# A change to a kernel

A Trainium2 kernel in raw Bass. Each change is traced through the code before it is run; then its result is given, and at the end why.

## The inputs

From the reference program:

~~~python
D_MODEL = 1024
BATCH = 1
SEQ = 256
DEPTH = 2
DEC_BATCH = 8
DEC_SEQ = 1
PAST_LEN = 1024
PAGE_SIZE = 128
GM_GROUPS = 4
GM_GROUP_DIM = D_MODEL // 16
W_A = GM_GROUPS * GM_GROUP_DIM
GM_CHUNK = 128
MLA_HEADS = 4
MLA_NOPE = 64
MLA_ROPE = 32
MLA_V = 64
MLA_Q_RANK = D_MODEL // 4
MLA_KV_RANK = D_MODEL // 8
W_B = MLA_HEADS * MLA_V
MLA_SCALE = (MLA_NOPE + MLA_ROPE) ** -0.5
ROPE_THETA = 10000.0
Q_BLOCK = 128
GDN_HEADS = 4
GDN_DK = 64
GDN_DV = 64
W_C = GDN_HEADS * GDN_DV
QKV_DIM = GDN_HEADS * (2 * GDN_DK + GDN_DV)
CONV_W = 4
GDN_CHUNK = 64
MEM_TOKENS = 256
MEM_HEADS = 4
MEM_DIM = 64
W_M = MEM_HEADS * MEM_DIM
N_BRANCH = 4
BR_WIDTH = 256
N_GROUPS = 4
EXPERTS_PER_GROUP = 8
N_EXPERTS = N_GROUPS * EXPERTS_PER_GROUP
TOP_K = 2
D_EXPERT = D_MODEL // 4
EPS = 1e-6
IN_SPLITS = (2 * W_A, MLA_Q_RANK, MLA_KV_RANK, MLA_ROPE, QKV_DIM, W_C, GDN_HEADS, GDN_HEADS, W_M, N_BRANCH * D_MODEL)
IN_DIM = sum(IN_SPLITS)
~~~

The reference program's inputs, by name, type and shape:

~~~text
x_prompt: float32 [1, 256, 1024]
mem_prompt: float32 [1, 256, 1024]
x_sample: float32 [8, 1, 1024]
cache_mla_ckv: float32 [2, 80, 128, 128]
cache_mla_kr: float32 [2, 80, 128, 32]
cache_mem_k: float32 [2, 8, 256, 4, 64]
cache_mem_v: float32 [2, 8, 256, 4, 64]
state_gdn: float32 [2, 8, 4, 64, 64]
state_conv: float32 [2, 8, 3, 768]
page_table: int32 [8, 8]
norm1_g: float32 [2, 1024]
w_in: float32 [2, 1024, 6312]
gm_norm_g: float32 [2, 256]
gm_ws: float32 [2, 4, 128, 128]
gm_b: float32 [2, 4, 128]
mla_cq_g: float32 [2, 256]
mla_w_uq: float32 [2, 256, 4, 96]
mla_qn_g: float32 [2, 64]
mla_qr_g: float32 [2, 32]
mla_ckv_g: float32 [2, 128]
mla_kr_g: float32 [2, 32]
mla_w_uk: float32 [2, 128, 4, 64]
mla_kn_g: float32 [2, 64]
mla_w_uv: float32 [2, 128, 4, 64]
gdn_conv_w: float32 [2, 4, 768]
gdn_a_log: float32 [2, 4]
gdn_dt_bias: float32 [2, 4]
gdn_out_g: float32 [2, 64]
mem_norm_g: float32 [2, 1024]
mem_w_kv: float32 [2, 1024, 512]
mem_qn_g: float32 [2, 64]
mem_kn_g: float32 [2, 64]
w_branch: float32 [2, 4, 256, 1024]
w_out: float32 [2, 1024, 1024]
norm2_g: float32 [2, 1024]
moe_wg: float32 [2, 1024, 4]
moe_bg: float32 [2, 4]
moe_we: float32 [2, 1024, 32]
moe_be: float32 [2, 32]
moe_w_gate: float32 [2, 32, 1024, 256]
moe_w_up: float32 [2, 32, 1024, 256]
moe_w_down: float32 [2, 32, 256, 1024]
~~~

## The kernel

This version passes the check below. Parts that the changes do not touch are left out, as marked.

~~~python
from contextlib import ExitStack
import numpy as np
import concourse.bass as bass
from concourse import mybir
F32 = mybir.dt.float32
F32R = mybir.dt.float32r
I32 = mybir.dt.int32
U32 = mybir.dt.uint32
ALU = mybir.AluOpType
ACT = mybir.ActivationFunctionType
AX = mybir.AxisListType
P = 128
D_MODEL = 1024
KT = D_MODEL // P
DEPTH = 2
NP_TOK = 256
NS_TOK = 8
T = NP_TOK + NS_TOK
CHUNKS = ((0, P), (P, P), (NP_TOK, NS_TOK))
H = 4
HD = 64
ROPE = 32
QK = HD + ROPE
RANK = 128
PAGES = 8
SUB = 16
NPG = NS_TOK * PAGES
POOL = 80
MEM = 256
EPS = 1e-6
# ... lines 31 to 38 left out
RING, SPILL_RING = 7, 2
EARLY = 3
assert SPILL % 4 == 0 and NS_TOK <= W
# ... lines 42 to 44 left out
def quad_order():
    order = []
    for v in range(BASE):
# ... lines 48 to 50 left out
        order.append(("base", v))
# ... lines 52 to 56 left out
RANK_OF = {quad: r for r, quad in enumerate(ORDER)}
def pieces():
    order = []
    for v in range(BASE):
        for j in range(4):
            order.append((RANK_OF["base", v], j))
# ... lines 63 to 65 left out
        order += [(RANK_OF["base", v], 4), (RANK_OF["base", v], 5)]
    return order
PIECES = pieces()
GROUPS = ((0, 1), (2, 3), (4, 5), (6, 7), (8, 9), (10,), (11,))
GROUP_OF = {v: g for g, members in enumerate(GROUPS) for v in members}
MERGES = {(2, 0): 0, (3, 0): 1, (4, 0): 2, (5, 1): 3, (6, 2): 4, (7, 0): 5}
ONE_HOTS = {(1, 1): ("base", 1), (2, 2): ("spill", 1), (3, 2): ("base", 2), (4, 2): ("base", 3)}
GATHERS = (("base", 0), ("spill", 0), ("base", 1), ("spill", 1), ("base", 2), ("base", 3))
def plan():
    home, loads, last, uses = {}, [], {}, {}
    seen = {"base": 0, "spill": 0}
    for at, (v, j) in enumerate(PIECES):
# ... lines 78 to 80 left out
        if kind == "spill":
            slot = RING - SPILL_RING + n % SPILL_RING
        else:
            slot = n if n < RING else (n - RING) % (RING - SPILL_RING)
        uses[slot] = uses.get(slot, 0) + 1
        home[v, j] = (slot, uses[slot])
        loads.append((last.get(slot, 0), at, v, j, slot))
        last[slot] = at + 1
    return home, [(v, j, slot, release) for release, at, v, j, slot in sorted(loads)]
HOME, LOADS = plan()
MLA_SCALE = QK ** -0.5
MEM_SCALE = HD ** -0.5
TM_V, TM_CKV, TM_KR, TM_BETA, TM_ALPHA, TM_W = 0, 256, 384, 416, 420, 424
FM_U, FM_CQ, FM_QKV, FM_ZG, FM_MQ, FM_N = 0, 2, 4, 10, 12, 14
# ... lines 95 to 101 stand in the diff
    _at += _n
CONST_W = _at
VEC_COLS = dict(g1=8, cq_g=2, conv=24, gdn_g=1, mq_g=1, memn_g=8, g2=8, ws0=2, b0=2, kn_g=1)
VEC_AT, _at = {}, 0
for _name, _n in VEC_COLS.items():
# ... lines 107 to 116 left out
def constants():
    c = np.zeros((P, CONST_W), np.float32)
    p = np.arange(P)
    def put(name, a):
        a = np.asarray(a, np.float32).reshape(-1, CONST_COLS[name])
        c[:a.shape[0], CONST_AT[name]:CONST_AT[name] + CONST_COLS[name]] = a
    put("ident", np.eye(P))
    put("tri", p[:, None] <= p[None, :])
    put("blk", p[:, None] // HD == p[None, :] // HD)
    lev = [(p[:, None] // (2 << k) == p[None, :] // (2 << k)) & (p[:, None] // (1 << k) % 2 == 0)
           & (p[None, :] // (1 << k) % 2 == 1) for k in range(7)]
    put("lev", np.stack(lev, 1))
    put("causal", np.where(p[None, :] <= p[:, None], 0.0, NEG))
    half = ROPE // 2
# ... lines 131 to 133 left out
    put("rope", np.stack([np.cos(ang), np.sin(ang)], 2))
    n = np.arange(NS_TOK)
    nh_n, nh_h = np.arange(32) // H, np.arange(32) % H
    put("m832", np.broadcast_to(n[:, None] == nh_n[None, :], (P, NS_TOK, 32)))
    put("sel832", n[:, None] == nh_n[None, :])
    put("selrow", nh_n[:, None] == n[None, :])
    put("qr", (4 * np.arange(2)[None, :, None] + (p // ROPE)[:, None, None]) == nh_n[None, None, :])
    put("hsel", nh_h[:, None] == np.arange(H)[None, :])
    gn, gh, gv = p // 16, p // 4 % 4, p % 4
    put("selg", (n[:, None, None] == gn) & (np.arange(H)[None, :, None] == gh))
    put("mv", gv[:, None] == np.arange(4))
    put("m16", (gh[:, None, None] == np.arange(H)[None, :, None]) & (gv[:, None, None] == np.arange(4)))
    put("seln", gn[:, None] == n)
# ... lines 147 to 152 stand in the diff
    put("base", np.broadcast_to(P * np.arange(12), (P, 12)))
    put("twice", (p[:NS_TOK, None] == p[None, :]) | (p[:NS_TOK, None] + 32 == p[None, :]))
    put("outside", np.where((p < NS_TOK) | ((p >= 32) & (p < 32 + NS_TOK)), 0, -1))
    t = np.arange(2)
    put("mq", (n[None, :, None, None] == nh_n) & (2 * t[None, None, :, None] + (p // HD)[:, None, None, None]
                                                  == nh_h))
    return c
def build(nc, A):
    with ExitStack() as top:
# ... lines 162 to 168 left out
        xT = alloc(top, "xT", [P, KT, T])
        hT = alloc(top, "hT", [P, KT, T])
        tm = alloc(top, "tm", [P, 3, TM_W])
        cst = alloc(top, "cst", [P, CONST_W])
        ones = alloc(top, "ones", [P, P])
        epsc = alloc(top, "epsc", [P, 1])
        idf = alloc(top, "idf", [P, NS_TOK])
        vec = alloc(top, "vec", [P, VEC_W])
        row = alloc(top, "row", [P, ROW_W])
        bank = [top.enter_context(nc.psum_tensor(f"bank{i}", [P, 512], F32)) for i in range(8)]
        def C(name, *dims):
            a = cst[:, CONST_AT[name]:CONST_AT[name] + CONST_COLS[name]]
            if len(dims) == 2:
                return a.rearrange("p (a b) -> p a b", a=dims[0])
            if len(dims) == 3:
                return a.rearrange("p (a b c) -> p a b c", a=dims[0], b=dims[1])
            return a
# ... lines 186 to 191 left out
        class Phase:
            def __init__(self, name):
                self.name, self.ctx, self.sems, self.count = name, ExitStack(), {}, {}
            def sb(self, name, shape, dt=F32):
                return alloc(self.ctx, f"{self.name}_{name}", shape, dt)
            def sem(self, name):
                if name not in self.sems:
                    self.sems[name] = self.ctx.enter_context(
                        nc.semaphore(unique(f"{self.name}_{name}"), num=FIRST_SEM + len(self.sems)))
                return self.sems[name]
# ... lines 202 to 210 left out
        def stepper(ph, eng, default):
            count = {}
            def step(ins, name=default, wait=True):
                count[name] = count.get(name, 0) + 1
                ins.then_inc(ph.sem(name), 1)
                if wait:
                    eng.wait_ge(ph.sem(name), count[name])
# ... lines 218 to 253 stand in the diff
    return engine.tensor_tensor(low, x, high.bitcast(F32), ALU.subtract)
def multiply_split(pe, out, weights, x, start=True, stop=True):
    (wh, wl), (xh, xl) = weights, x
    pe.matmul(out, wh, xh, start=start, stop=False)
    pe.matmul(out, wh, xl, start=False, stop=False)
    return pe.matmul(out, wl, xh, start=False, stop=stop)
def project(nc, A, E, l, F):
    xT, hT, zT, tm, brT, ones, bank, C, V, R = (
        E[k] for k in ("xT", "hT", "zT", "tm", "brT", "ones", "bank", "C", "V", "R"))
    MIX_AT = 4
    with E["Phase"]("proj") as ph:
        S = ph.sem
        sq = ph.sb("sq", [P, KT, T])
        rstd = ph.sb("rstd", [P, T])
        wtm = ph.sb("wtm", [P, KT, TM_W])
        wfm = [ph.sb(f"wfm{i}", [P, KT, P]) for i in range(2)]
        wsp = [[ph.sb(f"wsp{i}{part}", [P, KT, P], F32R) for part in range(2)] for i in range(2)]
        hsp = [ph.sb(f"hsp{part}", [P, KT, T], F32R) for part in range(2)]
        uT = ph.sb("uT", [P, 2, T])
        gv = ph.sb("gv", [P, 3, 256])
        gsq = ph.sb("gsq", [P, 3, 256])
        ss = ph.sb("ss", [P, 3])
# ... lines 276 to 289 stand in the diff
            with sp.Fori(1, FM_N // 2) as t:
                for i in range(2):
                    tile = A["w_fm"][l, 2 * t + i]
                    sp.wait_ge(S(f"w{i}_split"), t)
                    sp.dma_start(wfm[i][:], tile).then_inc(S(f"wfm{i}_loaded"), 16)
            for i in range(2):
                gate_load(sp, S, A, l, F, i, i)
            for i in range(2):
                sp.wait_ge(S(f"gw{i}_loaded"), 16)
            sp.wait_ge(S("v_ready"), 2)
            sp.dma_start(A["o_gv"][l], gv[0:NS_TOK, 2, :]).then_inc(S("v_stored"), 16)
            sp.wait_ge(S("v_stored"), 16)
        @ph.b.vector
# ... lines 303 to 311 stand in the diff
            dve.wait_ge(S("rstd_ready"), 1)
            dve.wait_ge(S("vec_loaded"), 16)
            for k in range(KT):
                nc.vector.scalar_tensor_tensor(hT[:, k, :], xT[:, k, :], V("g1", k), rstd[:], ALU.mult,
                                               ALU.mult).then_inc(S("h_ready"), 1)
            dve.wait_ge(S("h_ready"), KT)
            for i in range(2):
                ks = slice(half * i, half * i + half)
                high_part(nc, hsp[0][:, ks], hT[:, ks]).then_inc(S("h_high"), 1)
            for i in range(2):
                ks = slice(half * i, half * i + half)
                dve.wait_ge(S("h_high"), i + 1)
                low_part(nc.vector, hsp[1][:, ks], hT[:, ks], hsp[0][:, ks]).then_inc(S("h_split"), 1)
            def split(t):
                for i in range(2):
                    if not isinstance(t, int) or t > 0:
                        dve.wait_ge(S(f"fm{i}_done"), t)
                    dve.wait_ge(S(f"wfm{i}_loaded"), 16 * t + 16)
                    high_part(nc, wsp[i][0][:], wfm[i][:]).then_inc(S(f"w{i}_high"), 1)
                    dve.wait_ge(S(f"w{i}_high"), t + 1)
# ... lines 332 to 337 stand in the diff
            step(nc.vector.tensor_reduce(ss[:], gsq[:], AX.X, ALU.add), "ss_ready", wait=False)
            split(1)
            split(2)
            dve.wait_ge(S("vroot_ready"), 1)
# ... lines 342 to 354 left out
            for a in range(2):
                step(nc.vector.tensor_scalar(mixed[:, a, NP_TOK:T], bank[0][:, NS_TOK * a:NS_TOK * a + NS_TOK],
                                             V("ws0", a), V("b0", a), ALU.mult, ALU.add))
            dve.wait_ge(S("u_ready"), 1)
            step(tt(brT[:, 0:2, :], mixed[:], uT[:], ALU.mult))
            with dve.Fori(MIX_AT + 1, FM_N // 2) as t:
# ... lines 361 to 378 stand in the diff
                                        [h[:, k, :] for h in hsp], start=k == 0, stop=k == KT - 1)
                mm.then_inc(S(f"fm{i}_done"), 1)
            def pair(t):
                for i in range(2):
                    pe.wait_ge(S(f"w{i}_split"), t + 1)
                    pe.wait_ge(S(f"fm{i}_copied"), t)
                    tile(i)
            pe.wait_ge(S("h_split"), 2)
# ... lines 387 to 392 stand in the diff
            pe.wait_ge(S("ws_ready"), 1)
            for c in range(2):
                for g in range(H):
                    o = HD * (g % 2)
# ... lines 397 to 399 left out
            for a in range(2):
                mm = pe.transpose(bank[0][:, NS_TOK * a:NS_TOK * a + NS_TOK], gv[0:NS_TOK, 2, P * a:P * a + P],
                                  C("ident")[0:NS_TOK, 0:NS_TOK])
            mm.then_inc(S("vT_done"), 1)
            with pe.Fori(MIX_AT, FM_N // 2) as t:
# ... lines 405 to 416 stand in the diff
                for i in range(2):
                    act.wait_ge(S(f"fm{i}_done"), t + 1)
                    nc.scalar.copy(zT[:, 2 * t + i, :] if isinstance(t, int)
                                   else zT[:, bass.ds(2 * t + i, 1), :].squeeze(1), bank[4 + i][:, 0:T])\
                        .then_inc(S(f"fm{i}_copied"), 1)
            pair(0)
            for i in range(2):
                act.wait_ge(S(f"fm{i}_copied"), 1)
            nc.scalar.activation(uT[:], zT[:, FM_U:FM_U + 2, :], ACT.Gelu).then_inc(S("u_ready"), 1)
            pair(1)
            act.wait_ge(S("ss_ready"), 1)
            nc.scalar.activation(ss[:], ss[:], ACT.Sqrt, bias=E["epsc"][:], scale=1.0 / 256)\
                .then_inc(S("vroot_ready"), 1)
            with act.Fori(2, FM_N // 2) as t:
                pair(t)
MLA_TILES, GDN_TILES = 8, 16
def gate_load(sp, S, A, l, F, slot, tile, used=None):
# ... lines 434 to 436 left out
    sp.dma_start(F["wf"][slot][:], src).then_inc(S(f"gw{slot}_loaded"), 16)
def gate_multiply(pe, S, E, F, slot, loads, to, copied=None):
    if not isinstance(loads, int) or loads:
        pe.wait_ge(S(f"gw{slot}_loaded"), 16 * loads)
    if copied is not None:
        pe.wait_ge(S("gate_copied"), copied)
    for k in range(KT):
        mm = pe.matmul(E["bank"][to][:, 0:T], F["wf"][slot][:, k, :], E["hT"][:, k, :], start=k == 0,
                       stop=k == KT - 1)
    mm.then_inc(S("gate_done"), 1)
def gate_copy(nc, act, S, E, F, r, of):
# ... lines 448 to 450 left out
    nc.scalar.copy(dst, E["bank"][of][:, 0:T]).then_inc(S("gate_copied"), 1)
def memory(nc, A, E, l, F):
    zT, brT, bank, C, V, R, ones = (E[k] for k in ("zT", "brT", "bank", "C", "V", "R", "ones"))
    with E["Phase"]("mem") as ph:
        S = ph.sem
# ... lines 456 to 474 left out
        pblk = ph.sb("pblk", [P, 2, NS_TOK, 32])
        outs = ph.sb("outs", [32, H, HD])
        ckT = ph.sb("ckT", [P, NS_TOK, 2, MEM])
        cv = ph.sb("cv", [P, NS_TOK, 2, 256])
        @ph.b.sync
        def _(sp):
            q0 = MLA_TILES + GDN_TILES
            sp.dma_start(wkv[:], A["w_kv"][l]).then_inc(S("wkv_loaded"), 16)
            for r in range(2, GATE_TILES - q0):
                gate_load(sp, S, A, l, F, r % 2, q0 + r, used=r - 1)
                if r == 3:
                    sp.dma_start(ckT[:], A["memkT"][l]).then_inc(S("ck_loaded"), 16)
                if r == 5:
                    sp.dma_start(cv[:], A["memv"][l]).then_inc(S("cv_loaded"), 16)
            sp.wait_ge(S("kv_ready"), 1)
            for i in range(2):
                sp.dma_start(A["o_mem"][l, :, i], kv[:, :, 256 * i:256 * i + 256]).then_inc(S("kv_stored"), 16)
            for i in range(2):
                sp.dma_start(F["wbr"][i][:], A["w_br"][l, i]).then_inc(S("wbr_loaded"), 16)
            sp.wait_ge(S("wbr_loaded"), 32)
            sp.wait_ge(S("kv_stored"), 32)
        @ph.b.tensor
        def _(pe):
# ... lines 498 to 500 left out
            for k in range(KT):
                mm = pe.matmul(bank[0][:, 0:MEM], ones[:], sq[:, k, :], start=k == 0, stop=k == KT - 1)
# ... lines 503 to 575 left out
            for t in range(2):
                mm = pe.matmul(bank[t][:, 0:NS_TOK], outs[:, 2 * t:2 * t + 2, :].rearrange("p a b -> p (a b)"),
# ... lines 578 to 580 left out
        def _(act):
            def gates(*tiles):
                for r in tiles:
                    gate_copy(nc, act, S, E, F, r, 4 if r == 6 else 6 if r == 7 else 6 + r % 2)
            gates(0, 1)
            act.wait_ge(S("memss_done"), 1)
            nc.scalar.activation(rstd[:], bank[0][:, 0:MEM], ACT.Sqrt, bias=E["epsc"][:], scale=1.0 / D_MODEL)\
                .then_inc(S("root_ready"), 1)
            act.wait_ge(S("qss_done"), 1)
            for t in range(2):
                nc.scalar.activation(qsq[:, t, :], bank[1 + t][:, 0:T], ACT.Sqrt, bias=E["epsc"][:],
                                     scale=1.0 / HD).then_inc(S("qroot_ready"), 1)
            gates(2, 3, 4, 5)
            act.wait_ge(S("kss_ready"), 1)
            nc.scalar.activation(kss[:], kss[:], ACT.Sqrt, bias=E["epsc"][:], scale=1.0 / HD)\
                .then_inc(S("kroot_ready"), 1)
            act.wait_ge(S("shift_s"), 1)
            nc.scalar.activation(scs[:], scs[:], ACT.Exp, scale=MEM_SCALE).then_inc(S("exps_done"), 1)
            act.wait_ge(S("sc_copied"), 4)
            nc.scalar.activation(sc[:], sc[:], ACT.Exp, scale=MEM_SCALE).then_inc(S("exp_done"), 1)
            gates(6, 7)
            for i in range(4):
                c, half = i // 2, i % 2
                act.wait_ge(S("pT_done"), i + 1)
                nc.scalar.copy(pT[:, half, :, P * c:P * c + P], bank[i][:].rearrange("p (h t) -> p h t", h=H))\
                    .then_inc(S("pT_copied"), 1)
        @ph.b.vector
        def _(dve):
# ... lines 609 to 669 left out
            for half in range(2):
                last = nc.vector.tensor_tensor(pblk[:, half], C("m832", NS_TOK, 32),
                                               psT[:, half].unsqueeze(1).to_broadcast([P, NS_TOK, 32]), ALU.mult)
# ... lines 673 to 684 left out
            for t in range(2):
                step(nc.vector.tensor_copy(brT[:, 6 + t, NP_TOK:T], bank[t][:, 0:NS_TOK]))
def mla(nc, A, E, l, F):
    with ExitStack() as both:
        sb = lambda name, shape, dt=F32: E["alloc"](both, f"mla_{name}", shape, dt)
        B = dict(
# ... lines 691 to 695 left out
            ck=sb("ck", [P, NS_TOK, PAGES * RANK]),
            kr=sb("kr", [P, NS_TOK, PAGES * ROPE]),
            krp=sb("krp", [P, 2, PAGES, 4 * ROPE]),
            ids=sb("ids", [P, NS_TOK], U32))
        mla_prompt(nc, A, E, l, B, F)
        mla_decode(nc, A, E, l, B, F)
def rotate(step, nc, x, cos, sin, tmp, name="dve_step"):
    half = ROPE // 2
# ... lines 704 to 708 left out
def mla_prompt(nc, A, E, l, B, F):
    zT, tm, bank, C, V, R, ones = (E[k] for k in ("zT", "tm", "bank", "C", "V", "R", "ones"))
    q, kc, ckvn, latT, wuk = (B[k] for k in ("q", "kc", "ckvn", "latT", "wuk"))
    with E["Phase"]("mlap") as ph:
        S = ph.sem
# ... lines 714 to 732 left out
        def _(sp):
            sp.dma_start(wuq[:], A["w_uq"][l]).then_inc(S("wuq_loaded"), 16)
            sp.dma_start(wuk[:], A["w_uk"][l]).then_inc(S("wuk_loaded"), 16)
            for r in range(2, MLA_TILES):
                gate_load(sp, S, A, l, F, r % 2, r, used=r - 1)
            sp.wait_ge(S("latent_ready"), 2)
            sp.dma_start(A["o_ckv"][l], ckvn[:]).then_inc(S("latent_stored"), 16)
            sp.dma_start(A["o_kr"][l], krn[:]).then_inc(S("latent_stored"), 16)
            sp.wait_ge(S("latent_stored"), 32)
        @ph.b.gpsimd
        def _(pool):
            pool.wait_ge(S("ids_ready"), 1)
            for n in range(NS_TOK):
                rows = bass.IndirectOffsetOnAxis(ap=B["ids"][:, n:n + 1], axis=0)
                pool.indirect_dma_start(B["ck"][:, n, :], None, A["ckv"], rows).then_inc(E["ck_loaded"], 16)
                pool.indirect_dma_start(B["kr"][:, n, :], None, A["kr"], rows).then_inc(E["kr_loaded"], 16)
            pool.wait_ge(E["kr_loaded"], 16 * NS_TOK * (l + 1))
            pool.sem_inc(S("kr_here"), 1)
            pool.wait_ge(S("kr_here"), 1)
            for g in range(2):
                nc.gpsimd.tensor_copy(B["krp"][:, g].rearrange("p i (j d) -> p i j d", j=4),
                                      B["kr"][:, 4 * g:4 * g + 4, :].rearrange("p j (i d) -> p i j d", i=PAGES))\
                    .then_inc(S("krp_ready"), 1)
            pool.wait_ge(S("krp_ready"), 2)
            pool.wait_ge(E["ck_loaded"], 16 * NS_TOK * (l + 1))
        @ph.b.tensor
        def _(pe):
# ... lines 760 to 833 left out
        def _(act):
# ... lines 835 to 847 left out
            nc.scalar.copy(ckvT[:], bank[4][:, 0:T]).then_inc(S("ckvT_ready"), 1)
            act.wait_ge(S("zeroed"), 2)
            for c, (t0, n) in enumerate(CHUNKS):
                act.wait_ge(S("q_done"), c + 1)
                nc.scalar.copy(q[0:n, c, :], bank[1 + c][0:n, 0:H * QK]).then_inc(S("q_ready"), 1)
# ... lines 853 to 881 left out
            nc.scalar.copy(pT0[:, 0, :], bank[7][:]).then_inc(S("pT_ready"), 1)
            for s in range(2):
                act.wait_ge(S("pT_done"), s + 2)
                nc.scalar.copy(pT1[:, s, :], bank[s][:]).then_inc(S("pT_ready"), 1)
# ... lines 886 to 890 left out
        def _(dve):
            step = E["stepper"](ph, dve, "dve_step")
            tt, red = nc.vector.tensor_tensor, nc.vector.tensor_reduce
            idf = E["idf"]
            step(nc.vector.tensor_copy(B["ids"][:], idf[:]), "ids_ready")
            step(nc.vector.tensor_scalar(idf[:], idf[:], float(POOL * SUB), None, ALU.add), wait=False)
# ... lines 897 to 973 left out
def mla_decode(nc, A, E, l, B, F):
    brT, bank, C, V, ones = (E[k] for k in ("brT", "bank", "C", "V", "ones"))
# ... lines 976 to 978 left out
    with E["Phase"]("mlad") as ph:
        S = ph.sem
# ... lines 981 to 1004 left out
        def _(sp):
            sp.dma_start(wukT[:], A["w_ukT"][l]).then_inc(S("wukT_loaded"), 16)
            sp.dma_start(wuv[:], A["w_uv"][l]).then_inc(S("wuv_loaded"), 16)
            for i in range(2):
                gate_load(sp, S, A, l, F, i, MLA_TILES + i)
            for i in range(2):
                sp.wait_ge(S(f"gw{i}_loaded"), 16)
        @ph.b.tensor
        def _(pe):
# ... lines 1014 to 1095 left out
        def _(act):
            for b in range(0, NPG // 4 + 4, 2):
                act.wait_ge(S("ckT_done"), b + 1)
                dst = ckT[:, 4 * b:4 * b + 4, :] if b < NPG // 4 else krT[:, (b - NPG // 4) // 2, 0:4, :]
                nc.scalar.copy(dst.rearrange("p a b -> p (a b)"), bank[4 + b % 4][:]).then_inc(S("ckT_even"), 1)
            for b in range(NPG // 2):
                act.wait_ge(S("raw_done"), b + 1)
                if b >= RAW:
                    act.wait_ge(S("summed"), b - RAW + 1)
                nc.scalar.activation(sqr[:, b % RAW, :], bank[4 + b % RAW][:], ACT.Square)\
                    .then_inc(S("squared"), 1)
            act.wait_ge(S("summed"), NPG // 2)
            nc.scalar.activation(ssq[:], ssq[:], ACT.Sqrt, bias=E["epsc"][:], scale=1.0 / HD)\
                .then_inc(S("root_ready"), 1)
            act.wait_ge(S("shift"), 1)
            nc.scalar.activation(sc[:], sc[:], ACT.Exp, bias=mx[:, 2:3], scale=MLA_SCALE).then_inc(S("exp_done"), 1)
            act.wait_ge(S("out_done"), 1)
            for t in range(2):
                nc.scalar.copy(brT[:, 2 + t, :], bank[t][:, 0:T])
        @ph.b.vector
        def _(dve):
# ... lines 1117 to 1182 left out
def gdn(nc, A, E, l, F):
    zT, tm, brT, bank, C, V, R, ones = (E[k] for k in ("zT", "tm", "brT", "bank", "C", "V", "R", "ones"))
    N = NS_TOK
    GS = 3 * HD + 2
    with E["Phase"]("gdn") as ph:
        S = ph.sem
# ... lines 1189 to 1227 left out
        def _(sp):
            sp.dma_start(buf[:], A["sconv"][l]).then_inc(S("buf_loaded"), 16)
            sp.dma_start(A["o_conv"][l], raw[:, :, NP_TOK - 3:NP_TOK]).then_inc(S("stored"), 16)
            sp.dma_start(A["o_convs"][l, :, :, 2, :], raw[:, :, NP_TOK:T]).then_inc(S("stored"), 16)
            sp.dma_start(st[:], A["sgdn"][l]).then_inc(S("state_loaded"), 16)
            sp.wait_ge(S("buf_loaded"), 16)
            for i in range(2):
                sp.dma_start(A["o_convs"][l, :, :, i, :], buf[:, :, i + 1, :]).then_inc(S("stored"), 16)
            for r in range(2, 9):
                gate_load(sp, S, A, l, F, r % 2, MLA_TILES + r, used=r - 1)
            with sp.Fori(1, 7) as k:
                gate_load(sp, S, A, l, F, 1, MLA_TILES + 8 + k, used=k + 8)
            gate_load(sp, S, A, l, F, 0, MLA_TILES + 15, used=9)
            sp.dma_start(F["memT"][:], A["memT"]).then_inc(S("mem_loaded"), 16)
            gate_load(sp, S, A, l, F, 1, MLA_TILES + GDN_TILES + 1, used=15)
            gate_load(sp, S, A, l, F, 0, MLA_TILES + GDN_TILES, used=16)
            sp.wait_ge(S("state_s_ready"), 1)
            sp.dma_start(A["o_gdns"][l], st[:]).then_inc(S("stored"), 16)
            sp.wait_ge(S("state_ready"), 8)
            sp.dma_start(A["o_gdn"][l], ST[:]).then_inc(S("stored"), 16)
            sp.wait_ge(S("mem_loaded"), 16)
            sp.wait_ge(S("gw0_loaded"), 16 * 6)
            sp.wait_ge(S("gw1_loaded"), 16 * 10)
            sp.wait_ge(S("stored"), 96)
        @ph.b.tensor
        def _(pe):
# ... lines 1254 to 1372 left out
        def _(act):
# ... lines 1374 to 1392 left out
            for j in range(2):
# ... lines 1394 to 1396 left out
                nc.scalar.copy(bB[:, j].rearrange("p h t -> p (h t)"), bank[4 * j + 1][:]).then_inc(S("bB_done"), 1)
# ... lines 1398 to 1410 left out
            for j in range(2):
                act.wait_ge(S("kvT_done"), j + 1)
                nc.scalar.copy(kv[:, j], bank[j][:]).then_inc(S("kv_ready"), 1)
# ... lines 1414 to 1419 left out
        def _(dve):
# ... lines 1421 to 1589 left out
def mix(nc, A, E, l, F):
    xT, brT, bank = (E[k] for k in ("xT", "brT", "bank"))
    g0, gT = F["g0"], F["gT"]
    with E["Phase"]("mix") as ph:
        S = ph.sem
# ... lines 1595 to 1609 left out
        def _(sp):
            for i in range(4):
                sp.dma_start(wo[i][:], A["w_out"][l, i]).then_inc(S(f"wo{i}_loaded"), 16)
            sp.dma_start(wrt[:], A["w_rt"][l]).then_inc(S("wrt_loaded"), 16)
            with sp.Fori(1, KT // 2) as i:
                for s in range(2):
                    src = A["w_br"][l, 2 * i + s]
                    sp.wait_ge(S(f"p{s}_done"), 4 * i)
                    sp.dma_start(w[s][:], src).then_inc(S(f"w{s}_loaded"), 16)
            for v, j, slot, release in LOADS[:EARLY]:
                at = slice(TILE // 2 * (j % 2), TILE // 2 * (j % 2) + TILE // 2)
                for g in range(4):
                    sp.dma_start(E["early"][slot][g][:], A["w_x"][l, 4 * ORDER[v][1] + g, j // 2][:, at])\
                        .then_inc(S("early_loaded"), 16)
            for i in range(4):
                sp.wait_ge(S("o_done"), i + 1)
                sp.dma_start(wo[i][:], A["w_out"][l, 4 + i]).then_inc(S(f"wo{i}_loaded"), 16)
            sp.wait_ge(S("early_loaded"), 64 * EARLY)
        @ph.b.tensor
        def _(pe):
            def pair(i):
                for s in range(2):
                    if not isinstance(i, int):
                        pe.wait_ge(S(f"w{s}_loaded"), 16 * i)
# ... lines 1634 to 1642 left out
            def follow(k):
                pe.wait_ge(S("sq_ready"), k + 1)
                for c, (t0, n) in enumerate(CHUNKS):
                    mm = pe.matmul(bank[RT_SQUARES + c][0:n, 0:1], sq[k % 2][:, t0:t0 + n], E["ones"][:, 0:1],
                                   start=k == 0, stop=k == KT - 1)
                mm.then_inc(S("ss_done"), 1)
                pe.matmul(bank[RT_LOGITS][0:36, 0:T], wrt[:, k, :], xT[:, k, :], start=k == 0, stop=k == KT - 1)
                for part in range(2):
# ... lines 1651 to 1653 left out
                    for c, (t0, n) in enumerate(CHUNKS):
                        mm = pe.transpose(bank[2 + part][0:n, P * c:P * c + P].bitcast(F32R),
                                          parts[part][k % 2][:, t0:t0 + n], identr[:])
# ... lines 1657 to 1660 left out
            for dt in range(KT):
                i = dt % 4
                pe.wait_ge(S(f"wo{i}_loaded"), 16 * (dt // 4) + 16)
# ... lines 1664 to 1672 left out
        def _(act):
            def sigmoid(dt):
                nc.scalar.activation(gates(dt, 0, 4), gates(dt, 0, 4), ACT.Sigmoid).then_inc(S("gates_ready"), 1)
            sigmoid(0)
            sigmoid(1)
            with act.Fori(2, KT) as dt:
                sigmoid(dt)
            nc.scalar.activation(warm[:], E["epsc"][:], ACT.Sqrt).then_inc(S("root_here"), 1)
            act.wait_ge(S("tail_set"), 1)
            for k in range(KT):
                at = slice(P * k, P * k + P)
                for part in range(2):
                    act.wait_ge(S(f"part{part}_turned"), k + 1)
                    nc.scalar.copy(xTM[:, 2 * part:2 * part + 2, at],
                                   bank[2 + part][:, 0:2 * P].rearrange("p (c d) -> p c d", c=2))\
                        .then_inc(S(f"part{part}_copied"), 1)
                    nc.scalar.copy(xTM[32 * part:32 * part + NS_TOK, 4, at], bank[2 + part][0:NS_TOK, 2 * P:3 * P])\
                        .then_inc(S(f"part{part}_copied"), 1)
        @ph.b.vector
        def _(dve):
# ... lines 1693 to 1710 left out
            nc.vector.tensor_copy(identr[:], E["C"]("ident")).then_inc(S("identr_ready"), 1)
# ... lines 1712 to 1716 left out
            for dt in range(KT):
                dve.wait_ge(S("o_done"), dt + 1)
                tt(xT[:, dt, :], xT[:, dt, :], bank[dt % 2][:, 0:T], ALU.add).then_inc(S("x_ready"), 1)
# ... lines 1720 to 1722 left out
                tt(sq[dt % 2][:], xT[:, dt, :], xT[:, dt, :], ALU.mult).then_inc(S("sq_ready"), 1)
# ... lines 1724 to 1726 left out
                high_part(nc, high, xT[:, dt, :]).then_inc(S("split_ready"), 1)
                dve.wait_ge(S("split_ready"), 2 * dt + 1)
                low_part(nc.vector, low, xT[:, dt, :], high).then_inc(S("split_ready"), 1)
# ... lines 1730 to 1738 left out
        sb = lambda name, shape: E["alloc"](shared, name, shape, F32)
        E = dict(E, zT=reused[:, 0:z].rearrange("p (k t) -> p k t", k=FM_N), brT=sb("brT", [P, 8, T]))
# ... lines 1741 to 1743 left out
        mla(nc, A, E, l, dict(F, gT=g0, at=0, spare=reused[:, z + 2 * w:]))
        F.update(gT=sb("gT", [P, GATE_TILES - MLA_TILES, T]),
                 memT=reused[:, z + 2 * w:].rearrange("p (k m) -> p k m", k=KT))
        gdn(nc, A, E, l, dict(F, at=0))
        F.update(wbr=[sb(f"wbr{i}", [P, 8, P]) for i in range(2)])
        memory(nc, A, E, l, dict(F, at=GDN_TILES))
        xTM = E["alloc"](across, "xTM", [P, 5, D_MODEL], F32R, "right")
        half = TILE // 2
# ... lines 1752 to 1757 left out
def moe(nc, A, E, l):
    xT, hT, tm, xTM, ones, bank, C, V, R = (E[k] for k in ("xT", "hT", "tm", "xTM", "ones", "bank", "C", "V", "R"))
# ... lines 1760 to 1762 left out
    with E["Phase"]("moe") as ph:
        S = ph.sem
        flat = hT[:].rearrange("p k t -> p (k t)")
# ... lines 1766 to 1788 left out
        items = ph.sb("items", [1, 2 * SPILL], I32)
# ... lines 1790 to 1798 left out
        hb = dict(base=flat[:, 0:2 * P * KT].rearrange("p (k w) -> p k w", k=KT), spill=rest[:, 0:KT * 2 * P].rearrange("p (k w) -> p k w", k=KT))
        spare = tm[:, 0:2, :].rearrange("p c w -> p (c w)")
# ... lines 1801 to 1809 left out
        def base_slot(v):
            kind, b = ORDER[v]
            return b + (0 if kind == "base" else BASE)
# ... lines 1813 to 1815 left out
        def _(sp):
            held = {}
            def registers(b):
                sp.wait_ge(S("items_ready"), 2)
                return [(sp.value_load(items[0:1, k:k + 1], min_val=0, max_val=NE - 1),
                         sp.value_load(items[0:1, SPILL + k:SPILL + k + 1], min_val=0, max_val=1))
                        for k in range(4 * b, 4 * b + 4)]
            for v, j, slot, release in LOADS[EARLY:]:
                kind, b = ORDER[v]
                i, at = j // 2, slice(HALF * (j % 2), HALF * (j % 2) + HALF)
                if release and not held:
                    held = registers(0)
                if release:
                    sp.wait_ge(S("piece_done"), release)
                if kind == "spill" and j == 0 and b:
                    held = registers(b)
                for g in range(4):
                    if kind == "base":
                        sp.dma_start(ring[slot][g][:], A["w_x"][l, 4 * b + g, i][:, at]).then_inc(S(f"w{slot}_loaded"), 16)
                    else:
# ... lines 1836 to 1841 stand in the diff
            pe.wait_ge(S("lgT_ready"), 1)
            pe.wait_ge(S("root_ready"), 3)
            for c, (t0, n) in enumerate(CHUNKS):
                mm = pe.transpose(bank[LG][0:n, 36 * c:36 * c + 36], lgT[:, t0:t0 + n], ident[0:36, 0:36])
            mm.then_inc(S("lg_done"), 1)
            pe.wait_ge(S("both_ready"), 1)
            for c in range(3):
                mm = pe.matmul(bank[CNT][0:NE, 0:1], both[:, NE * c:NE * c + NE], ones[:, 0:1],
                               start=c == 0, stop=c == 2)
            mm.then_inc(S("count_done"), 1)
            pe.matmul(bank[SLOT][:, 0:3 * NE], C("stri"), both[:], start=True, stop=False)
            pe.matmul(bank[SLOT][:, NE:3 * NE], ones[:], both[:, 0:2 * NE], start=False, stop=False)
            pe.matmul(bank[SLOT][:, 2 * NE:3 * NE], ones[:], both[:, 0:NE], start=False, stop=True)\
                .then_inc(S("rank_done"), 1)
            pe.wait_ge(S("xrep_ready"), 1)
            pe.matmul(bank[XROW][:, 0:NE], xrep, C("stri")[0:NE, 0:NE], start=True, stop=True)\
                .then_inc(S("xrow_done"), 1)
            pe.matmul(bank[CNT][0:NE, 4:5], C("stri")[0:NE, 0:NE], ncnt[:, 1:2], start=True, stop=True)\
                .then_inc(S("off_done"), 1)
            pe.wait_ge(S("tok_ready"), 1)
            pe.matmul(bank[LG][:, 0:2], C("twice")[0:NS_TOK, :], tok[0:NS_TOK, :, 2], start=True, stop=True)\
                .then_inc(S("tok2_done"), 1)
            def spread(into, column):
                for c, (t0, n) in enumerate(CHUNKS):
                    mm = pe.matmul(bank[into][:, t0:t0 + n], column(c)[0:n].to_broadcast([n, P]), ident[0:n, 0:n],
# ... lines 1867 to 1871 left out
            pe.matmul(bank[CNT][0:1, 32:32 + 2 * SPILL], ones[0:NE, 0:1], table[:].rearrange("p a b -> p (a b)"),
# ... lines 1873 to 1886 left out
            def weights_here(v, j):
                slot, use = HOME[v, j]
                if use > (slot < EARLY):
                    pe.wait_ge(S(f"w{slot}_loaded"), 64 * (use - (slot < EARLY)))
                return ring[slot]
# ... lines 1892 to 1922 left out
            def combine(group, d):
                n = KT * group + d
                for v in GROUPS[group]:
# ... lines 1926 to 1928 left out
                if n >= 2:
                    pe.wait_ge(S("added"), n - 1)
                into, last = bank[6 + d % 2][:, 0:T], GROUPS[group][-1]
                for v in GROUPS[group]:
                    pe.matmul(into, high[:, v % 2, P * d:P * d + P], Q[:, v % 2, :], start=v == GROUPS[group][0], stop=False)
                    mm = pe.matmul(into, low[:, v % 2, P * d:P * d + P], Q[:, v % 2, :], start=False, stop=v == last)
                mm.then_inc(S("comb_done"), 1)
            for k in range(KT):
                gather("base", 0, k)
# ... lines 1938 to 1942 left out
            for v in range(BASE):
                spills = [spill_step(v, j) for j in range(4)]
                for j in range(4):
                    gate_up("base", v, j)
# ... lines 1947 to 1962 left out
                if v % 2 and v + 1 < BASE:
                    for k in range(4):
                        gather("base", (v + 1) // 2, k)
                turn(rank("base", v))
                if v % 2 and v + 1 < BASE:
                    for k in range(4, KT):
                        gather("base", (v + 1) // 2, k)
# ... lines 1970 to 1972 left out
                down(rank("base", v), 0)
                down(rank("base", v), 1)
            for d in range(KT):
                combine(len(GROUPS) - 1, d)
        @ph.b.scalar
        def _(act):
            act.wait_ge(S("root_set"), 1)
            for c, (t0, n) in enumerate(CHUNKS):
                nc.scalar.activation(root[0:n, c:c + 1], bank[RT_SQUARES + c][0:n, 0:1], ACT.Sqrt,
                                     bias=E["epsc"][0:n], scale=1.0 / D_MODEL).then_inc(S("root_ready"), 1)
# ... lines 1983 to 2001 left out
            def turned_out(v):
# ... lines 2003 to 2005 left out
                nc.scalar.copy(aT[v % 2], bank[2][:, 0:256].rearrange("p (a b) -> p a b", a=2))\
                    .then_inc(S("aT_ready"), 1)
            def result(v):
# ... lines 2009 to 2011 left out
                for h in range(2):
                    nc.scalar.copy(high[:, v % 2, COLS * h:COLS * h + COLS], bank[4 + h][:]).then_inc(S("high_ready"), 1)
            def row_out(r, of):
                act.wait_ge(S("spread_done"), r + 1)
                nc.scalar.copy(rows[:, r, :], bank[of][:, 0:T]).then_inc(S("rows_ready"), 1)
            for r in range(2):
                row_out(r, (4, 7)[r])
            for k in range(KT):
                expert_order("base", 0, k)
            for r in range(3):
                row_out(2 + r, (4, 7, 5)[r])
            for v in range(BASE):
                spills = [spill_step(v, j) for j in range(4)]
                for j in range(4):
                    if j == 3:
                        silu("base", v)
# ... lines 2028 to 2041 left out
                if v % 2 and v + 1 < BASE:
                    for k in range(4):
                        expert_order("base", (v + 1) // 2, k)
                turned_out(rank("base", v))
                if v % 2 and v + 1 < BASE:
                    for k in range(4, KT):
                        expert_order("base", (v + 1) // 2, k)
                result(rank("base", v))
        @ph.b.vector
        def _(dve):
# ... lines 2052 to 2060 left out
            for c, (t0, n) in enumerate(CHUNKS):
# ... lines 2062 to 2081 left out
            step(tt(ohg[:], ohg[:], C("valid").unsqueeze(2).to_broadcast([P, 3, 4]), ALU.mult))
# ... lines 2083 to 2087 left out
            experts = C("iota")[:, 0:NE]
# ... lines 2089 to 2093 left out
            step(ts(above[:], C("iota")[0:NE, 1:BLOCKS + 1], float(W), ncnt[:, 0:1], ALU.mult, ALU.is_lt))
            step(red(ncnt[:, 1:2], above[:], AX.X, ALU.add))
            step(ts(xrep, ones[0:NE, :], ncnt[:, 1:2], float(W), ALU.mult, ALU.mult), "xrep_ready", wait=False)
            dve.wait_ge(S("rank_done"), 1)
            step(ts(ranked[:], earlier, float(W), None, ALU.is_ge), wait=False)
            step(stt(by_chunk(full[:]), experts.unsqueeze(1).to_broadcast([P, 3, NE]), float(W), by_chunk(earlier),
                     ALU.mult, ALU.add))
            step(stt(full[:], ranked[:], float(W * NE - W), full[:], ALU.mult, ALU.add), wait=False)
# ... lines 2102 to 2105 left out
            step(stt(extraX[:], experts, -float(W), bank[XROW][:, 0:NE], ALU.mult, ALU.add))
# ... lines 2107 to 2113 left out
            step(ts(jj[:], C("iota")[0:NE, 0:SPILL], ncnt[:, 2:3], None, ALU.subtract))
            step(ts(flag, jj[:], 0.0, None, ALU.is_ge))
            step(stt(flag, jj[:], ncnt[:, 1:2], flag, ALU.is_lt, ALU.mult))
            step(ts(held, flag, C("slot")[0:NE, 0:1], None, ALU.mult), "table_ready", wait=False)
            dve.wait_ge(S("tok2_done"), 1)
            step(vec.tensor_copy(spilt[:, :, 0:2], tok[:, :, 0:2]), wait=False)
            step(ts(spilt[:, :, 2], bank[LG][:, 0:2], C("outside"), None, ALU.add))
            step(tt(shifted[:], spilt[:].rearrange("p i c -> p (i c)").unsqueeze(2).to_broadcast([P, 6, N]),
                    C("base").unsqueeze(1).to_broadcast([P, 6, N]), ALU.subtract))
# ... lines 2123 to 2149 left out
            def add(group, d):
                n = KT * group + d
                dve.wait_ge(S("comb_done"), n + 1)
                if group:
                    dve.wait_ge(S("added"), n - KT + 1)
                tt(xT[:, d, :], xT[:, d, :], bank[6 + d % 2][:, 0:T], ALU.add).then_inc(S("added"), 1)
# ... lines 2156 to 2203 left out
OUTS = dict(
    o_x=(P, KT, T), o_ckv=(DEPTH, P, 3, RANK), o_kr=(DEPTH, P, 3, ROPE), o_gdn=(DEPTH, P, 2, HD),
    o_conv=(DEPTH, P, 6, 3), o_mem=(DEPTH, P, 2, 2, MEM), o_gdns=(DEPTH, P, 16, HD),
    o_convs=(DEPTH, P, 6, 3, NS_TOK), o_gv=(DEPTH, NS_TOK, 256))
def arrange(I):
# ... lines 2209 to 2217 left out
    twice = lambda a: np.concatenate([a, a], -1)[..., None]
# ... lines 2219 to 2274 left out
    A = {n: nc.dram_tensor("in_" + n, a.shape, mybir.dt.from_np(a.dtype), kind="ExternalInput").ap()
         for n, a in arrays.items()}
    for n, shape in OUTS.items():
        A[n] = nc.dram_tensor(n, shape, F32, kind="ExternalOutput").ap()
    build(nc, A)
    return restore(run_bass_kernel_spmd(nc, [{"in_" + n: a for n, a in arrays.items()}], core_ids=[0]).results[0])
~~~

## The check

Each version is built for the chip and then run in the instruction-level simulator with its race detector on. The run must end, and the outputs must be finite and agree with the reference within bounds. A version can fail by a data race, a semaphore race, a deadlock, NaN or inf, wrong values, a read of memory that it has not written, or a refusal by the build. The simulator fills memory that was never written with NaN and refuses most reads of bytes that still belong to an earlier tile.

## Change 1, to the kernel above

~~~diff
--- before.py
+++ after.py
@@ -95,7 +95,7 @@
 GATE_TILES = 4 * KT
 CONST_COLS = dict(ident=128, tri=128, blk=128, lev=7 * 128, causal=128, rope=96, m832=256, sel832=32,
                   selrow=8, qr=64, hsel=4, selg=512, mv=4, m16=16, seln=8, rev=8, mq=512,
-                  stri=128, sub=1, iota=128, valid=3, slot=12, base=12, twice=128, outside=1)
+                  stri=128, sub=1, last8=8, iota=128, valid=3, slot=12, base=12, twice=128, outside=1)
 CONST_AT, _at = {}, 0
 for _name, _n in CONST_COLS.items():
     CONST_AT[_name] = _at
@@ -147,6 +147,7 @@
     put("rev", np.broadcast_to(np.arange(8, 0, -1), (P, 8)))
     put("sub", p % SUB)
     put("stri", p[:, None] < p[None, :])
+    put("last8", p[:, None] % 32 == 24 + n)
     put("iota", np.broadcast_to(np.arange(P), (P, P)))
     put("valid", np.stack([p >= 0, p >= 0, p < NS_TOK], 1))
     put("slot", p[:, None] + P * np.arange(12))
@@ -218,36 +219,9 @@
             return step
         env = dict(locals())
         env.pop("nc"), env.pop("A")
-        start(nc, A, env)
         for l in range(DEPTH):
             for phase in PHASES:
                 phase(nc, A, env, l)
-        finish(nc, A, env)
-def start(nc, A, E):
-    with E["Phase"]("start") as ph:
-        pages = ph.sb("pages", [P, NS_TOK], I32)
-        @ph.b.sync
-        def _(sp):
-            sp.dma_start(E["xT"][:], A["xT"]).then_inc(ph.sem("loaded"), 16)
-            sp.dma_start(E["cst"][:], A["cst"]).then_inc(ph.sem("loaded"), 16)
-            sp.dma_start(pages[:], A["pages"]).then_inc(ph.sem("loaded"), 16)
-            sp.wait_ge(ph.sem("loaded"), 48)
-        @ph.b.vector
-        def _(dve):
-            nc.vector.memset(E["tm"][:], 0.0)
-            nc.vector.memset(E["ones"][:], 1.0)
-            nc.vector.memset(E["epsc"][:], EPS).then_inc(ph.sem("set"), 1)
-            dve.wait_ge(ph.sem("set"), 1)
-            dve.wait_ge(ph.sem("loaded"), 48)
-            nc.vector.tensor_scalar(E["idf"][:], pages[:], float(SUB), E["C"]("sub"), ALU.mult, ALU.add)\
-                .then_inc(ph.sem("set"), 1)
-            dve.wait_ge(ph.sem("set"), 2)
-def finish(nc, A, E):
-    with E["Phase"]("finish") as ph:
-        @ph.b.sync
-        def _(sp):
-            sp.dma_start(A["o_x"], E["xT"][:]).then_inc(ph.sem("stored"), 16)
-            sp.wait_ge(ph.sem("stored"), 16)
 def high_part(nc, high, x):
     return nc.vector.tensor_copy(high, x)
 def low_part(engine, low, x, high):
@@ -276,14 +250,24 @@
         ws = ph.sb("ws", [P, H, P])
         bias = ph.sb("bias", [P, 2, P])
         mixed = ph.sb("mixed", [P, 2, T])
+        few = ph.sb("few", [P, TM_W])
+        pages = ph.sb("pages", [P, NS_TOK], I32)
+        half = KT // 2
         @ph.b.sync
         def _(sp):
+            if l == 0:
+                for i in range(2):
+                    ks = slice(half * i, half * i + half)
+                    sp.dma_start(xT[:, ks], A["xT"][:, ks]).then_inc(S(f"x{i}_loaded"), 16)
             sp.dma_start(wtm[:], A["w_tm"][l]).then_inc(S("wtm_loaded"), 16)
             sp.dma_start(E["vec"][:], A["vec"][l]).then_inc(S("vec_loaded"), 16)
             for i in range(2):
                 sp.dma_start(wfm[i][:], A["w_fm"][l, i]).then_inc(S(f"wfm{i}_loaded"), 16)
             sp.dma_start(E["row"][:], A["row"][l].partition_broadcast(P)).then_inc(S("row_loaded"), 16)
             sp.dma_start(ws[:], A["gm_ws"][l]).then_inc(S("ws_loaded"), 16)
+            if l == 0:
+                sp.dma_start(E["cst"][:], A["cst"]).then_inc(S("cst_loaded"), 16)
+                sp.dma_start(pages[:], A["pages"]).then_inc(S("cst_loaded"), 16)
             for g in range(2):
                 sp.dma_start(bias[HD * g:HD * g + HD], A["gm_b"][l, g].partition_broadcast(HD))\
                     .then_inc(S("bias_loaded"), 16)
@@ -303,9 +287,14 @@
         def _(dve):
             step = E["stepper"](ph, dve, "dve_step")
             tt = nc.vector.tensor_tensor
-            half = KT // 2
+            if l == 0:
+                nc.vector.memset(ones[:], 1.0)
+                nc.vector.memset(E["epsc"][:], EPS)
+                nc.vector.memset(tm[:], 0.0).then_inc(S("set"), 1)
             for i in range(2):
                 ks = slice(half * i, half * i + half)
+                if l == 0:
+                    dve.wait_ge(S(f"x{i}_loaded"), 16)
                 tt(sq[:, ks], xT[:, ks], xT[:, ks], ALU.mult).then_inc(S("sq_ready"), 1)
             dve.wait_ge(S("root_ready"), 1)
             nc.vector.reciprocal(rstd[:], rstd[:]).then_inc(S("rstd_ready"), 1)
@@ -332,6 +321,9 @@
                     low_part(nc.vector, wsp[i][1][:], wfm[i][:], wsp[i][0][:]).then_inc(S(f"w{i}_split"), 1)
             split(0)
             dve.wait_ge(S("ws_loaded"), 16)
+            if l == 0:
+                dve.wait_ge(S("cst_loaded"), 32)
+                step(nc.vector.tensor_scalar(E["idf"][:], pages[:], float(SUB), C("sub"), ALU.mult, ALU.add))
             tt(ws[:], ws[:], C("tri").unsqueeze(1).to_broadcast([P, H, P]), ALU.mult).then_inc(S("ws_ready"), 1)
             dve.wait_ge(S("gelu_done"), 1)
             step(tt(gsq[:], gv[:], gv[:], ALU.mult))
@@ -361,18 +353,25 @@
                 split(t)
         @ph.b.tensor
         def _(pe):
+            if l == 0:
+                pe.wait_ge(S("set"), 1)
             for k in range(KT):
                 pe.wait_ge(S("sq_ready"), 1 + 2 * k // KT)
                 mm = pe.matmul(bank[0][:, 0:T], ones[:], sq[:, k, :], start=k == 0, stop=k == KT - 1)
             mm.then_inc(S("ss_done"), 1)
             pe.wait_ge(S("wtm_loaded"), 16)
-            for c, (t0, n) in enumerate(CHUNKS):
+            for c in range(2):
                 for k in range(KT):
                     if c == 0:
                         pe.wait_ge(S("h_ready"), k + 1)
-                    mm = pe.matmul(bank[1 + c][0:n, 0:TM_W], hT[:, k, t0:t0 + n], wtm[:, k, :],
+                    mm = pe.matmul(bank[1 + c][:, 0:TM_W], hT[:, k, P * c:P * c + P], wtm[:, k, :],
                                    start=k == 0, stop=k == KT - 1)
                 mm.then_inc(S("tm_done"), 1)
+            for k in range(KT):
+                g = k % 4
+                mm = pe.matmul(bank[3][32 * g:32 * g + 32, 0:TM_W], hT[:, k, T - 32:T], wtm[:, k, :],
+                               start=k < 4, stop=k >= 4)
+            mm.then_inc(S("tm_done"), 1)
             def tile(i):
                 for k in range(KT):
                     mm = multiply_split(pe, bank[4 + i][:, 0:T], [w[:, k, :] for w in wsp[i]],
@@ -387,6 +386,12 @@
             for i in range(2):
                 pe.wait_ge(S(f"w{i}_split"), 1)
                 tile(i)
+                if i == 0:
+                    if l == 0:
+                        pe.wait_ge(S("cst_loaded"), 32)
+                    pe.wait_ge(S("few_copied"), 1)
+                    pe.matmul(bank[0][0:NS_TOK, 0:TM_W], C("last8"), few[:], start=True, stop=True)\
+                        .then_inc(S("few_done"), 1)
             with pe.Fori(1, MIX_AT) as t:
                 pair(t)
             pe.wait_ge(S("v_ready"), 2)
@@ -405,12 +410,18 @@
                 pair(t)
         @ph.b.scalar
         def _(act):
+            if l == 0:
+                act.wait_ge(S("set"), 1)
             act.wait_ge(S("ss_done"), 1)
             nc.scalar.activation(rstd[:], bank[0][:, 0:T], ACT.Sqrt, bias=E["epsc"][:],
                                  scale=1.0 / D_MODEL).then_inc(S("root_ready"), 1)
-            for c, (t0, n) in enumerate(CHUNKS):
+            for c in range(2):
                 act.wait_ge(S("tm_done"), c + 1)
-                nc.scalar.copy(tm[0:n, c, :], bank[1 + c][0:n, 0:TM_W]).then_inc(S("tm_copied"), 1)
+                nc.scalar.copy(tm[:, c, :], bank[1 + c][:, 0:TM_W]).then_inc(S("tm_copied"), 1)
+            act.wait_ge(S("tm_done"), 3)
+            nc.scalar.copy(few[:], bank[3][:, 0:TM_W]).then_inc(S("few_copied"), 1)
+            act.wait_ge(S("few_done"), 1)
+            nc.scalar.copy(tm[0:NS_TOK, 2, :], bank[0][0:NS_TOK, 0:TM_W]).then_inc(S("tm_copied"), 1)
             act.wait_ge(S("tm_copied"), 3)
             nc.scalar.activation(gv[:], tm[:, :, TM_V:TM_V + 256], ACT.Gelu).then_inc(S("gelu_done"), 1)
             def pair(t):
@@ -1836,6 +1847,11 @@
                         e, used = held[g]
                         sp.dma_start(ring[slot][g][:], A["w_x"][l, e, i][:, at], cond=used)\
                             .then_inc(S(f"w{slot}_loaded"), 16)
+            if l == DEPTH - 1:
+                for d in range(KT):
+                    sp.wait_ge(S("added"), KT * (len(GROUPS) - 1) + d + 1)
+                    sp.dma_start(A["o_x"][:, d, :], xT[:, d, :]).then_inc(S("x_stored"), 16)
+                sp.wait_ge(S("x_stored"), 16 * KT)
         @ph.b.tensor
         def _(pe):
             ident = C("ident")
~~~

### Trace

1. Hunks in order.
 - `CONST_COLS` gains `last8=8` and `constants()` fills it. `CONST_W` grows by 8 columns, and later constants shift by name.
 - `start` and `finish` go. With them go the loads of `xT`, `cst`, `pages`, the memsets of `tm`, `ones`, `epsc`, the `idf` computation and the store of `o_x`.
 - `project` gains `few` [128,424] and `pages` [128,8] I32, and `half` moves up.
 - Sync at `l == 0` loads `xT` in halves (`x0_loaded`, `x1_loaded`), then `cst` and `pages` (`cst_loaded`, to 32).
 - DVE at `l == 0` does three memsets (`set`), waits for the x halves, and computes `idf` before the `ws` mask.
 - PE waits for `set`. Chunk 2 of the token-major product becomes eight 32-row matmuls in four quadrants of bank 3. A `last8` matmul goes into bank 0.
 - ACT waits for `set`, copies bank 3 to `few`, then bank 0 to `tm[0:8, 2]`.
 - `moe` sync in the last layer stores `o_x` per `d`, using `added` and `x_stored`.

2. `last8`: `n = np.arange(NS_TOK)` is set above, and no printed line between rebinds it. `p[:, None] % 32 == 24 + n` groups as (p%32)==(24+n), giving (128,8), which fits `reshape(-1, 8)`. Ones stand at rows 24..31 of each quadrant. Offsets are computed from the dictionary, so the insertion moves nothing that is addressed by number.

3. Space: `few` is 1696 bytes, `pages` 32 and `last8` 32. The printed `proj` buffers total roughly 80 KiB. The growth is small, and the full total cannot be formed because other allocations are omitted.

4. The quadrant matmuls. The stationary operand is `hT[:, k, T - 32:T]`, columns 232..263, K=128, M=32; the moving operand is `wtm[:, k, :]`, 424 columns, under 512.
 - k=0: g=0, partitions 0..31, start. k=1: 32..63, start. k=3: 96..127, start. k=4: g=0, start=False, stop. k=7: 96..127, stop.
 - Does the start at k=1 wipe the partial of k=0? The Trainium skill's PSUM page says a first matmul clears bits over the bank only in the quadrants it writes, so quadrant 0 keeps its bits and k=4 adds. Quadrant g ends with terms g and g+4.
 - Every output fills a whole quadrant at a legal start (0/32/64/96). These are column tiles of one full row span, so the row-tile collision warning does not apply.

5. Summation: `few[32g + r]` holds the partial for token 232+r. `last8` selects r=24+n, token 256+n, and sums four quadrants, so all eight k terms are present once. Bank 0 rows 0..7 receive exactly the old chunk 2. Rows outside the selection are multiplied by zero; do they hold NaN? All 128 partitions of bank 3 were written from finite `hT` columns, so no. Operands are both F32 in SBUF, output is PSUM.

6. Counting `tm_done`: c=0, c=1, then one on k=7, total 3. ACT waits 1, 2, 3. The one increment on the last of eight matmuls is enough, since the tensor engine page states that matmuls complete in program order. `hT` is complete: the c=0 loop waited `h_ready` up to 8.

7. Bank 0 reuse. Could the `last8` matmul overwrite `ss` before ACT's Sqrt has read it? PE has passed `h_ready`, which DVE raises after `rstd_ready`, which follows `wait_ge(S("root_ready"), 1)`. The read is finished. After it, the `vT` transposes write bank 0 again; PE first waits `v_ready` 2. Its producing lines are partly omitted, but DVE reaches them only after `gelu_done`, which follows `tm_copied` 3, the copy out of bank 0. In between, PE writes banks 4 and 5 only.

8. Cycle check at l=0.
 - PE: `tile(0)` needs `w0_split` 1; `split(0)` on DVE waits only for loads and its own steps. Then PE needs `cst_loaded` 32 and `few_copied` 1.
 - ACT: `few_copied` needs `tm_done` 3, already issued by PE before `tile(0)`. ACT then waits `few_done`, which PE supplies before `tile(1)`.
 - PE's `Fori(1, MIX_AT)` needs `fm0_copied` 1 from `pair(0)`, which comes after Gelu, after `few_done`. Sync issues all first loads without a wait on compute. No cycle is seen; at l=1 the same order holds without the guarded waits.

9. Readers of what `start` used to set.
 - `ones`: PE waits `set`. `epsc`: ACT waits `set`, which is on the third DVE memset; the PSUM page gives VectorE a strict FIFO queue and engine-attached increments on completion.
 - `tm`: memset is before ACT's copies through that same wait. Gelu reads `tm[:, :, 0:256]`, with partitions 8..127 of chunk 2 zero from it. In l=1 those rows remain untouched: `moe`'s visible `spare` is `tm[:, 0:2, :]`.
 - `xT`: i=0 reads k 0..3 after `x0_loaded` 16, i=1 reads k 4..7 after `x1_loaded` 16; the `hT` loop comes after both.

10. Readers of `cst`. DVE's first printed read is `C("sub")`, directly after `wait_ge(S("cst_loaded"), 32)`. Two DMAs share the semaphore, but 32 is the full sum, so no partial count can satisfy it. The `C("tri")` product follows. PE's first read is `last8`, behind its own wait of 32, and `C("ident")` is later. No printed ACT line in this phase reads `cst`. `vec` and `row` keep their own semaphores.

11. `idf` is made from `pages` with the same instruction as before, once at l=0, with a stepped wait. Its reader in `mla_prompt` is in a later phase, and `mla_prompt` adds to it after that read in each layer, as before. The extra `dve_step` is counted by the stepper itself. Whether the phase semaphore range has room for the new names lies in omitted lines.

12. The output store. KT=8 and 7 groups: d=0 waits `added` 49, d=3 waits 52, d=7 waits 56. `add` increments once per n = 8*group+d, so n=48 brings 49 and n=55 brings 56. Is `xT[:, d]` final at that value? n=48+d is group 6, the last. Concurrent adds touch other `d` slices. Calls to `add` are in omitted lines, but its own wait `n - KT + 1` and PE's `n - 1` fix the numbering.
 - The loop comes after every weight load in sync, so it withholds no load. `x_stored` reaches 16*8=128, matching the final wait, and the eight slices cover (P, KT, T).

13. Weighing: no fault was found in ordering, values or legality. The riskiest new access is the four interleaved groups in bank 3 followed by the bank 0 overwrite. The first is closed by `start=k < 4` acting per quadrant, the second by the `h_ready` chain and `few_copied`. The remaining doubt is in unseen semaphore limits and omitted readers. The forecast is that the version should pass.

Verdict before the run: it passes the check (chance of passing: 85 in 100).

### Result

The version passed the check. It also gave the right result on a Trainium2 chip.

## Why change 1 passed

A near version failed with a semaphore race:

~~~text
SemaphoreRace: DVE (I-100) waits for semaphore $110 proj_x_loaded >= 16, which can be met by SP (I-52) (incremented it to 16) and also by SP (I-53) (incremented it to 32): on hardware the wait may pass after either.
~~~

From that version to this one:

~~~diff
--- before.py
+++ after.py
@@ -259,5 +259,5 @@
                 for i in range(2):
                     ks = slice(half * i, half * i + half)
-                    sp.dma_start(xT[:, ks], A["xT"][:, ks]).then_inc(S("x_loaded"), 16)
+                    sp.dma_start(xT[:, ks], A["xT"][:, ks]).then_inc(S(f"x{i}_loaded"), 16)
             sp.dma_start(wtm[:], A["w_tm"][l]).then_inc(S("wtm_loaded"), 16)
             sp.dma_start(E["vec"][:], A["vec"][l]).then_inc(S("vec_loaded"), 16)
@@ -295,5 +295,5 @@
                 ks = slice(half * i, half * i + half)
                 if l == 0:
-                    dve.wait_ge(S("x_loaded"), 16 * i + 16)
+                    dve.wait_ge(S(f"x{i}_loaded"), 16)
                 tt(sq[:, ks], xT[:, ks], xT[:, ks], ALU.mult).then_inc(S("sq_ready"), 1)
             dve.wait_ge(S("root_ready"), 1)
~~~

The split load of `xT` could most easily have broken. At `l == 0` sync issues two DMAs on one queue, and DVE squares the first half after `dve.wait_ge(S(f"x{i}_loaded"), 16)`. Each half has its own semaphore, fed by one DMA, so 16 can only mean that this half has landed.

The near version had both DMAs increment `x_loaded` and waited for `16 * i + 16`. The message names DVE (I-100) waiting for 16, which SP (I-52) or SP (I-53) can meet. The wait at i=0 is the faulty one; at i=1 it is 32, the full sum.

The deciding rule comes from the DMA skill page and the message: DMAs from one issuing engine do not complete in order, and early engine completions of a second DMA can fill the count. The chip could therefore square stale bytes in the near version; that is not run there.

`cst_loaded` is also shared by two DMAs, but both its waits are for 32, the sum of both.

The quadrant partials hold because `start=k < 4` opens each 32-partition quadrant of bank 3 once, and the PSUM page limits the clearing to written quadrants. k=4 to 7 then add, and `C("last8")` sums the four partials.

The trace in hindsight. The forecast was right. Step 9 decided it for the near version's fault, pairing each half of `xT` with its own semaphore at 16; it did not say that one shared semaphore would race. Step 10 gave the sum argument for `cst_loaded`, and step 4 the quadrant rule. Step 7's "PE writes banks 4 and 5 only" is unsupported: the `for c`, `for g` matmuls before the `vT` transposes have their banks in left-out lines. Steps 3, 7, 9, 11 and 12 rest partly on left-out lines. The recounted values hold: `tm_done` 3, `added` 49 to 56, `x_stored` 128. The pass settles the doubts about space and semaphore room for the build, and the chip run gave the right result.

To carry over. When one load is split into several DMAs so that a reader can start on the first part, check that each partial wait has a semaphore that no other DMA increments unless that increment is ordered after the wait or after the increments the wait counts. A shared semaphore is sound for a wait on the full sum, and for a smaller count only under that same ordering.
